# A change to a kernel

A Trainium2 kernel in raw Bass. Each change is traced through the code before it is run; then its result is given, and at the end why.

## The inputs

From the reference program:

~~~python
D_MODEL = 1024
BATCH = 1
SEQ = 256
DEPTH = 2
HEAD_DIM = 64
ROPE_THETA = 500000.0
ROPE_DIM = HEAD_DIM // 4
NORM_EPS = 1e-6
Q_BLOCK = 128
NEG = -1e30
D_FF = 4 * D_MODEL
A_HEADS = 4
A_NOPE = HEAD_DIM - ROPE_DIM
A_VDIM = HEAD_DIM
A_KV_RANK = 128
IDX_HEADS = 4
IDX_DIM = 32
IDX_ROPE = IDX_DIM // 4
DSA_TOPK = 256
B_WIDTH = 256
S5_GROUP = 16
S5_GROUPS = B_WIDTH // S5_GROUP
S5_STATE = 64
S5_DT_MIN = 1e-3
S5_DT_MAX = 1e-1
C_HEADS = 8
C_KV_HEADS = 2
C_GROUP = C_HEADS // C_KV_HEADS
CMP_BLOCK = 32
CMP_STRIDE = 16
SEL_BLOCK = 64
SEL_TOPN = 16
SEL_FORCE = 1e9
WINDOW = 512
D_MIX = A_HEADS * A_VDIM + B_WIDTH + C_HEADS * HEAD_DIM
IN_SIZES = (
    A_HEADS * HEAD_DIM,
    A_KV_RANK,
    ROPE_DIM,
    IDX_HEADS * IDX_DIM,
    IDX_DIM,
    IDX_HEADS,
    B_WIDTH,
    C_HEADS * HEAD_DIM,
    6 * C_KV_HEADS * HEAD_DIM,
    3 * C_HEADS,
)
N_IN = sum(IN_SIZES)
kernel_name = "hybrid_dsa_s5_nsa_parallel_heads"
~~~

The reference program's inputs, by name, type and shape:

~~~text
x: float32 [1, 256, 1024]
positions: int32 [1, 256]
ln1_g: float32 [2, 1024]
w_in: float32 [2, 1024, 2124]
kv_norm_g: float32 [2, 128]
w_uk: float32 [2, 128, 4, 48]
w_uv: float32 [2, 128, 4, 64]
s5_lambda_re: float32 [2, 16, 64]
s5_lambda_im: float32 [2, 16, 64]
s5_log_step: float32 [2, 16]
s5_b_re: float32 [2, 16, 64, 16]
s5_b_im: float32 [2, 16, 64, 16]
s5_c_re: float32 [2, 16, 16, 64]
s5_c_im: float32 [2, 16, 16, 64]
s5_d: float32 [2, 16, 16]
s5_glu_w: float32 [2, 256, 256]
s5_glu_b: float32 [2, 256]
cmp_pos_k: float32 [2, 32, 64]
cmp_pos_v: float32 [2, 32, 64]
cmp_k_w1: float32 [2, 2048, 64]
cmp_k_w2: float32 [2, 64, 64]
cmp_v_w1: float32 [2, 2048, 64]
cmp_v_w2: float32 [2, 64, 64]
gain_a: float32 [2, 256]
gain_b: float32 [2, 256]
gain_c: float32 [2, 512]
w_out: float32 [2, 1024, 1024]
ln2_g: float32 [2, 1024]
w_up: float32 [2, 1024, 4096]
w_down: float32 [2, 4096, 1024]
final_g: float32 [1024]
~~~

## The kernel

This version passes the check below. Parts that the changes do not touch are left out, as marked.

~~~python
from contextlib import ExitStack
import numpy as np
import concourse.bass as bass
from concourse import mybir
F32 = mybir.dt.float32
F32R = mybir.dt.float32r
I32 = mybir.dt.int32
ALU = mybir.AluOpType
ACT = mybir.ActivationFunctionType
AX = mybir.AxisListType
PART = 128
D_MODEL = 1024
SEQ = 256
DEPTH = 2
TT = SEQ // PART
KB = D_MODEL // PART
D_FF = 4 * D_MODEL
EPS = 1e-6
NEG = -1e30
HD = 64
# ... lines 21 to 28 left out
PAIRS = S5_G // 2
CQ = 8
NC = SEQ // CQ
C_HEADS, C_KV, C_GRP = 8, 2, 4
# ... lines 33 to 49 left out
N_IN = O_GT + 3 * C_HEADS
RING = 4
PIECE = 1024
TILES = [(O_CQ - 512, 512), (0, O_CQ - 512), (O_CQ, 512), (O_KC, 512), (O_KC + 512, N_IN - O_KC - 512)]
P_IN = 4 * len(TILES)
P_OUT = 8
CHUNK = 512
CHUNKS = D_FF // CHUNK
PIECES = P_IN + P_OUT + 8 * CHUNKS
P_UP0 = P_IN + P_OUT
assert PIECES % RING == 0 and DEPTH == 2
def up_at(c):
    return P_UP0 + (8 * c - 4 if c else 0)
def down_at(c):
    return P_UP0 + min(8 * c + 8, 8 * CHUNKS - 4)
# ... lines 65 to 74 left out
    def __init__(self, sem, per, seed=0):
        self.sem, self.per, self.seed, self.made = sem, per, seed, 0
    def by(self, ins, n=1):
        ins.then_inc(self.sem, n)
        self.made += n
        return ins
    def at(self, layer, k):
        return layer * self.per + (self.seed + k)
class Steps:
    def __init__(self, eng, sem):
        self.eng, self.sem, self.n = eng, sem, 0
# ... lines 86 to 92 left out
def trunk(nc, x_in, positions, ln1_g, w_in, kv_norm_g, w_uk, w_uv, s5_lambda_re, s5_lambda_im,
          s5_log_step, s5_b_re, s5_b_im, s5_c_re, s5_c_im, s5_d, s5_glu_w, s5_glu_b, cmp_pos_k,
          cmp_pos_v, cmp_k_w1, cmp_k_w2, cmp_v_w1, cmp_v_w2, gain_a, gain_b, gain_c, w_out, ln2_g,
          w_up, w_down, final_g, out):
    ctx = ExitStack()
    with ctx:
        def sb(name, shape, dt=F32):
            return ctx.enter_context(nc.sbuf_tensor(name, shape, dt))
        def sig(name, per, seed=0):
            return Signal(ctx.enter_context(nc.semaphore(name)), per, seed)
# ... lines 103 to 110 left out
        cqr = sb("cqr", [PART, TT, C_HEADS * HD])
# ... lines 112 to 124 left out
        x = sb("x", [PART, TT, D_MODEL])
# ... lines 126 to 128 left out
        proj = sb("proj", [PART, TT, N_IN])
        projf = proj[:].rearrange("p t n -> p (t n)")
        z_relu = projf[:, 0:4 * SEQ]
        z_sq = projf[:, 4 * SEQ:8 * SEQ]
        o_sq = projf[:, 0:KB * SEQ].rearrange("p (k t) -> p k t", k=KB)
# ... lines 134 to 142 left out
        half_neg = sb("half_neg", [PART, 8])
# ... lines 144 to 153 left out
        vcol = sb("vcol", [PART, DEPTH, 85])
# ... lines 155 to 158 left out
        vrow_a = proj[0:40, 1, 0:DEPTH * PART].rearrange("p (l n) -> p l n", l=DEPTH)
        vrow_b = proj[0:45, 1, DEPTH * PART:2 * DEPTH * PART].rearrange("p (l n) -> p l n", l=DEPTH)
        step_rows = proj[32:40, 1, 2 * DEPTH * PART:2 * DEPTH * PART + 2 * DEPTH].rearrange("p (l g) -> p l g", l=DEPTH)
# ... lines 162 to 167 left out
        sp = sb("sp", [PART, 24, PAIRS])
# ... lines 169 to 175 left out
        ct = sb("ct", [PART, DEPTH, 2, PAIRS, 16])
        tab_zone = sb("tab_zone", [PART, 8 * SEQ])
        bp = tab_zone[:].rearrange("p (j i s h) -> p j i s h", j=PAIRS, i=2, s=CQ)
# ... lines 179 to 183 left out
        r1 = sb("r1", [PART, TT])
        r2 = sb("r2", [PART, TT])
        rkv = sb("rkv", [PART, TT])
        rg = sb("rg", [PART, 6])
        stat = sb("stat", [PART, 16])
# ... lines 189 to 195 left out
        iqr = sb("iqr", [PART, TT, PART])
        ikr = sb("ikr", [PART, TT, 4, I_DIM])
        cn = sb("cn", [PART, TT, A_RANK])
        ak = sb("ak", [PART, TT, A_HEADS, HD])
        av = sb("av", [PART, TT, A_HEADS, PART])
        vpad = sb("vpad", [PART, TT, 2, C_KV, 192])
        cx = dtmp[:, 0:2, :].rearrange("p v (q g n) -> p v q g n", q=16, g=C_KV)
        gk = sb("gk", [HD, 2, C_KV, 16])
        gt = sb("gt", [HD, 3, 2 * C_KV * 16])
        gvr = sb("gvr", [HD, C_HEADS, 16])
        kbd = sb("kbd", [PART, C_KV, 16])
        w2d = sb("w2d", [HD, PART])
        pc, pc2 = (cprob[:, i, :].rearrange("p (t h n) -> p t h n", t=TT, h=C_HEADS)
# ... lines 209 to 214 stand in the diff
        abias = isc
        ex = tab_zone[:, 0:3 * 384].rearrange("p (b n) -> p b n", b=3)
        sc = tab_zone[:, 3 * 384:5 * 384].rearrange("p (b n) -> p b n", b=2)
        pT = ptmp[:].rearrange("p b n -> p (b n)")[:, 0:2 * 384].rearrange("p (b n) -> p b n", b=2)
        pn = dtmp[:, 0:3].rearrange("p b n -> p (b n)")[:, 0:3 * 384].rearrange("p (b n) -> p b n", b=3)
        nmx = sb("nmx", [PART, 2, TT])
        sm = sb("sm", [PART, 3, TT])
        cf = sb("cf", [PART, 2, TT])
        ys = dtmp[:, 4, :]
        yg = dtmp[:, 5, :]
        yt = yz[:, 0, :]
        y2 = yz[:, 1, :]
        rk_hbm = [nc.dram_tensor(f"rk_hbm{i}", (PART, 2, PART), F32).ap() for i in range(DEPTH)]
        pb = [ctx.enter_context(nc.psum_tensor(f"pb{i}", [PART, 512], F32)) for i in range(8)]
# ... lines 229 to 235 left out
        raw_in = [sig(f"raw_in{i}", 16 * PIECES // RING) for i in range(RING)]
        hi_made = sig("hi_made", PIECES)
        lo_made = sig("lo_made", PIECES, RING)
        used = sig("used", PIECES, RING)
        x_new = sig("x_new", 16, 3)
# ... lines 241 to 243 left out
        sq_sum = sig("sq_sum", 5)
        r_made = sig("r_made", 5)
# ... lines 246 to 254 left out
        fg_in = sig("fg_in", 0)
# ... lines 256 to 316 left out
        yk_sb = sig("yk_sb", 1)
        yk_half = sig("yk_half", 1)
        y_sq = sig("y_sq", 1)
        y_in = sig("y_in", 1)
        y_th = sig("y_th", 1)
        y_g = sig("y_g", 1)
        glu_ps = sig("glu_ps", 1)
        glu_th = sig("glu_th", 1)
        b_made = sig("b_made", 1)
        osq = sig("osq", 2)
        st_ps = sig("st_ps", 2)
        c_open = sig("c_open", 1)
        relu_sb = sig("relu_sb", CHUNKS)
        zsq_sb = sig("zsq_sb", CHUNKS)
# ... lines 331 to 336 stand in the diff
        a_steps = ctx.enter_context(nc.semaphore("a_steps"))
        p_steps = ctx.enter_context(nc.semaphore("p_steps"))
        units = []
        for b in range(4):
            for h in (2 * b, 2 * b + 1):
                for br in range(2):
                    units.append(("C", h, br, b))
        for h in range(A_HEADS):
            units.append(("A", h, 0, h // 2))
        def load_b(eng, lyr, s):
            for i, bsrc in enumerate((s5_b_re, s5_b_im)):
                eng.dma_start(braw[:, i], bsrc[lyr].rearrange("(j g) p h -> (g p) j h", g=2)).then_inc(s.sem, 16)
        def load_c(eng, lyr):
            for i, csrc in enumerate((s5_c_re, s5_c_im)):
# ... lines 351 to 353 left out
        def load_params(eng, lyr, s):
            loads = []
            def ld(dst, src):
                loads.append(eng.dma_start(dst, src).then_inc(s.sem, 16))
# ... lines 358 to 382 left out
        def _(sp):
            sp.dma_start(step_rows, s5_log_step.rearrange("l (j g) -> j l g", g=2)).then_inc(step_row.sem, 16)
            sp.dma_start(vrow_a[0:8], ln1_g.rearrange("l (k p) -> k l p", p=PART)).then_inc(rows_a.sem, 16)
            sp.dma_start(vrow_a[8:16], s5_lambda_re.rearrange("l (j g) p -> j l (g p)", g=2)).then_inc(rows_a.sem, 16)
            sp.dma_start(vrow_a[16:24], s5_lambda_im.rearrange("l (j g) p -> j l (g p)", g=2)).then_inc(rows_a.sem, 16)
            sp.dma_start(vrow_a[24:32], ln2_g.rearrange("l (k p) -> k l p", p=PART)).then_inc(rows_a.sem, 16)
            sp.dma_start(pos_i[:], positions.rearrange("o (t p) -> p (o t)", p=PART)).then_inc(pos_loaded.sem, 16)
            def first_pieces(lyr, before):
                c0, w = TILES[0]
                for q in range(RING):
                    before(q)
                    raw_in[q].by(sp.dma_start(raw[:, q, 0:2 * w].rearrange("p (k n) -> p k n", k=2),
# ... lines 395 to 397 left out
            for r, src in ((0, gain_a), (2, gain_b), (4, gain_c), (8, kv_norm_g), (9, s5_glu_b)):
                n = src.shape[1] // PART
                sp.dma_start(vrow_b[r:r + n], src.rearrange("l (k p) -> k l p", p=PART)).then_inc(rows_b.sem, 16)
            sp.dma_start(vrow_b[11:13], s5_d.rearrange("l (k g) h -> k l (g h)", k=2)).then_inc(rows_b.sem, 16)
            for r, src in ((13, cmp_pos_k), (29, cmp_pos_v)):
                sp.dma_start(vrow_b[r:r + 16], src.rearrange("l (q r) d -> q l (r d)", r=2)).then_inc(rows_b.sem, 16)
            load_c(sp, 0)
            load_params(sp, 0, params0)
            for L in range(DEPTH):
                def piece(n, dst, src):
                    sp.wait_ge(lo_made.sem, lo_made.at(L, n + 1 - RING))
                    raw_in[n % RING].by(sp.dma_start(dst, src), 16)
                w_l = w_in[L].rearrange("(k p) n -> p k n", p=PART)
                n = RING
                for c0, w in TILES[1:]:
                    for q in range(4):
# ... lines 414 to 416 left out
                        if n == 11:
                            sp.wait_ge(tile_sb.sem, tile_sb.at(L, 1))
                            for t in range(TT):
                                for q in range(4):
                                    sp.dma_start(uc[32 * q + 16 * t:32 * q + 16 * t + 16],
                                                 proj[:, t, O_U + 64 * q:O_U + 64 * q + 64]).then_inc(uc_in.sem, 16)
                        if n == 16 and L < DEPTH - 1:
                            sp.wait_ge(ct_ps.sem, ct_ps.at(L, 1))
                            load_c(sp, L + 1)
                wo_l = w_out[L].rearrange("(k p) n -> p k n", p=PART)
                for half, _, qs, _ in OUT:
                    for q in qs:
                        piece(n, raw[:, n % RING, :].rearrange("p (k n) -> p k n", k=2),
                              wo_l[:, 2 * q:2 * q + 2, half * 512:half * 512 + 512])
                        n += 1
                        if n == 24:
                            sp.wait_ge(rk_sb.sem, rk_sb.at(L, 1))
                            sp.dma_start(rk_hbm[L], rk).then_inc(rk_out.sem, 16)
                            sp.wait_ge(rk_out.sem, rk_out.at(L, 16))
                            rows = rk_hbm[L].rearrange("(g i) j n -> i j g n", i=16)
                            for s in range(CQ):
                                for j in range(2):
                                    sp.dma_start(tk[16 * s:16 * s + 16, 8 * j:8 * j + 8, s:CQ, :].rearrange("p g s o -> p g (s o)"),
                                                 rows[:, j, :, 0:PART - 16 * s]).then_inc(tk_in.sem, 8 * 2)
                        if n == 26:
                            sp.wait_ge(yb_sb.sem, yb_sb.at(L, 1))
                            for t in range(TT):
                                for g in range(4):
                                    sp.dma_start(ytok[:, t, 64 * g:64 * g + 64],
                                                 yc[32 * g + 16 * t:32 * g + 16 * t + 16].rearrange("p s q o -> p s (q o)"))\
                                        .then_inc(yt_in.sem, 16)
                up_l = w_up[L].rearrange("(k p) n -> p k n", p=PART)
                down_l = w_down[L].rearrange("(f p) n -> p f n", p=PART)
                def up(c):
                    for q in range(4):
                        piece(up_at(c) + q, raw[:, q, :].rearrange("p (k n) -> p k n", k=2),
                              up_l[:, 2 * q:2 * q + 2, c * CHUNK:(c + 1) * CHUNK])
                def down(c):
                    for q in range(4):
                        piece(down_at(c) + q, raw[:, q, :], down_l[:, c * 4 + q, :])
                up(0)
# ... lines 458 to 472 stand in the diff
            step(pool.memset(ident[:], 0.0))
            def select(t, pattern, op, fill, base, mul):
                step(pool.affine_select(out=t, in_=t, compare_op=op, fill=fill, base=base,
                                        pattern=pattern, channel_multiplier=mul))
            ident_made.by(pool.affine_select(out=ident[:], in_=ident[:], compare_op=ALU.not_equal, fill=1.0, base=0,
                                             pattern=[[-1, PART]], channel_multiplier=1))
            for i in range(HALF):
                m = pool.memset(freq[:, i:i + 1], float(np.float32(THETA ** (-(2.0 * i) / ROT))))
            for i in range(I_HALF):
                m = pool.memset(freq[:, HALF + i:HALF + i + 1], float(np.float32(THETA ** (-(2.0 * i) / (2 * I_HALF)))))
            freq_set.by(m)
            def tt(o, a, b, op, wait=True):
                step(pool.tensor_tensor(o, a, b, op), wait)
            def ts(o, a, s1, s2, op0, op1=ALU.bypass):
                pool.nop(nofuse=True)
                step(pool.tensor_scalar(o, a, s1, s2, op0, op1) if s2 is not None
                     else pool.tensor_scalar(o, a, s1, None, op0))
            def cmul(oc, os, ac, as_, bc, bs, t, t2):
# ... lines 491 to 495 left out
                return pool.tensor_tensor(os, os, t2, ALU.add)
            big = [ptmp[:].rearrange("p b n -> p (b n)"), yz[:].rearrange("p b n -> p (b n)")]
            W = [t.rearrange("p (j s h) -> p j s h", j=PAIRS, s=CQ) for t in big]
            def prep(occ):
                lr, li = lam[0][:, occ], lam[1][:, occ]
                S = lambda i: sp[:, i, :]
# ... lines 502 to 504 left out
                ts(S(3), S(2), 1.0 / PI2, MAGIC, ALU.mult, ALU.add)
                ts(S(3), S(3), -MAGIC, None, ALU.add)
                for c in (C1, C2, C3):
                    ts(S(4), S(3), c, None, ALU.mult)
                    tt(S(2), S(2), S(4), ALU.subtract)
                ts(S(2), S(2), 3.1415925, -3.1415925, ALU.min, ALU.max)
                ts(S(4), S(2), PI2 / 4, PI2, ALU.is_gt, ALU.mult)
                ts(S(3), S(2), PI2 / 4, None, ALU.add)
# ... lines 513 to 515 left out
                den_s5.by(pool.tensor_tensor(S(7), S(5), S(6), ALU.add))
# ... lines 517 to 520 left out
                ts(S(11), S(11), -1.0, None, ALU.add)
                tt(S(13), S(11), lr, ALU.mult)
                tt(S(14), S(12), li, ALU.mult)
                tt(S(13), S(13), S(14), ALU.add)
# ... lines 525 to 530 left out
                zr = S(13).unsqueeze(2).to_broadcast([PART, PAIRS, 16])
                zi = S(15).unsqueeze(2).to_broadcast([PART, PAIRS, 16])
                T = [t[:, 0:16 * PAIRS].rearrange("p (j h) -> p j h", j=PAIRS) for t in big]
                for i, op in ((0, ALU.subtract), (1, ALU.add)):
# ... lines 535 to 543 left out
            def prep_inputs(occ):
                S = lambda i: sp[:, i, :]
# ... lines 546 to 551 left out
                for n in (1, 2, 4):
                    tt(pmag[:, :, n + 1:2 * n + 1], pmag[:, :, 1:n + 1],
                       pmag[:, :, n:n + 1].to_broadcast([PART, PAIRS, n]), ALU.mult, False)
# ... lines 555 to 557 left out
                A = [pa[:, i, :, CQ:0:-1].unsqueeze(3).to_broadcast([PART, PAIRS, CQ, 16]) for i in range(2)]
                B = [bb[:, i].unsqueeze(2).to_broadcast([PART, PAIRS, CQ, 16]) for i in range(2)]
                prep_w.by(cmul(bp[:, :, 0], bp[:, :, 1], A[0], A[1], B[0], B[1], *W))
            def double(e, n, m):
                w = [e[:, i, :, n:n + 1].to_broadcast([PART, PAIRS, m]) for i in range(2)]
# ... lines 563 to 565 left out
            def prep_outputs(occ):
# ... lines 567 to 571 left out
                step(pool.tensor_copy(dec[:, :, 1:NC], pmag[:, :, CQ:CQ + 1].to_broadcast([PART, PAIRS, NC - 1])))
# ... lines 573 to 578 left out
                A = [pa[:, i, :, 0:CQ].unsqueeze(3).to_broadcast([PART, PAIRS, CQ, 16]) for i in range(2)]
                B = [ct[:, occ, i].unsqueeze(2).to_broadcast([PART, PAIRS, CQ, 16]) for i in range(2)]
# ... lines 581 to 584 left out
                tt(ca[:, :, 0], ca[:, :, 0], W[0], ALU.add, False)
                prep_c.by(pool.tensor_tensor(ca[:, :, 1], ca[:, :, 1], W[1], ALU.subtract))
            def rstd(L, k, o, ss, n, scale=1.0):
                pool.wait_ge(sq_sum.sem, sq_sum.at(L, k))
                w = o.shape[1]
                mean = pst[:, 4 * (k - 1):4 * (k - 1) + w]
                ts(mean, ss, scale / n, EPS, ALU.mult, ALU.add)
                r_made.by(pool.tensor_tensor(o, mean, half_neg[:, 0:w], ALU.pow))
# ... lines 593 to 608 left out
            rstd(0, 1, r1[:], stat[:, 0:2], D_MODEL)
            prep_inputs(0)
            for L in range(DEPTH):
                rstd(L, 2, rkv[:], stat[:, 2:4], A_RANK)
# ... lines 613 to 620 left out
                for u in range(UNITS):
# ... lines 622 to 624 left out
                    for t, (a, b) in enumerate(((0, PART), (PART, 384))):
                        m = pool.tensor_tensor(pn[:, u % 3, a:b], ex[:, u % 3, a:b],
                                               cf[:, u % 2, t:t + 1].to_broadcast([PART, b - a]), ALU.mult)
                        if t == 0:
                            step(m, False)
                    pn_sb.by(m)
                    if u in (3, 7, 11, 15):
                        lo_out(20 + u // 4)
                rstd(L, 3, rg[:, 2:6], stat[:, 6:10], 1.0)
                rstd(L, 4, rg[:, 0:2], stat[:, 4:6], 1.0)
                rstd(L, 5, r2[:], stat[:, 10:12], D_MODEL)
                if L < DEPTH - 1:
                    pool.wait_ge(h_lo_made.sem, h_lo_made.at(L, 24))
                    pool.wait_ge(h_hi_made.sem, h_hi_made.at(L, 24))
                    load_b(pool, L + 1, first)
                    load_params(pool, L + 1, params)
# ... lines 641 to 647 stand in the diff
            def s5_exp(occ):
                step_s5.by(act.activation(sp[:, 0, :], lam[2][:, occ], ACT.Exp))
                act.wait_ge(lrs_s5.sem, lrs_s5.at(occ, 1))
                mag_s5.by(act.activation(sp[:, 1, :], sp[:, 21, :], ACT.Exp))
            def s5_trig(occ):
                act.wait_ge(den_s5.sem, den_s5.at(occ, 1))
                step(act.activation(sp[:, 8, :], sp[:, 2, :], ACT.Sin))
                trig_s5.by(act.activation(sp[:, 9, :], sp[:, 3, :], ACT.Sin))
            def h_parts(L, stage, gains, ks=range(KB)):
                for k in ks:
                    act.wait_ge(xT_ps.sem, xT_ps.at(L, (4 if stage == 2 else 0) + k // 2 + 1))
                    h_hi_made.by(act.activation(h_hi[:, k, :], xT_rows(k, stage),
                                                ACT.Copy, scale=gains[:, k:k + 1]))
            def hi(L, n):
                act.wait_ge(raw_in[n % RING].sem, raw_in[n % RING].at(L, 16 * (n // RING + 1)))
                act.wait_ge(used.sem, used.at(L, n + 1 - RING))
                hi_made.by(act.activation(w_hi[:, n % RING, 0:width(n)], raw[:, n % RING, 0:width(n)], ACT.Copy))
            def sums(L, c, s):
                for t in range(TT):
                    m = act.activation(projf[:, 0:D_MODEL], x[:, t, :], ACT.Square, accum_out=stat[:, c + t:c + t + 1])
                    if t < TT - 1:
                        step(m)
                s(m)
# ... lines 671 to 675 left out
            def vectors(i, src, a, b):
                act.wait_ge(vec_ps.sem, i)
                vec_sb.by(act.activation(vcol[:, :, a:b], src[:, 0:DEPTH * (b - a)].rearrange("p (l n) -> p l n", l=DEPTH),
# ... lines 679 to 682 left out
            for L in range(DEPTH):
# ... lines 684 to 690 left out
                sums(L, 0, sq_sum.by)
                for n in range(6, 8):
                    hi(L, n)
                def tile_out(i):
                    c0, w = TILES[i]
                    act.wait_ge(used.sem, used.at(L, 4 * i + 4))
                    for t in range(TT):
                        src = pb[4 + 2 * (i % 2) + t][:, 0:w]
                        dst = proj[:, t, c0:c0 + w]
                        if c0 == O_CQ:
                            src = src.rearrange("p (g j d) -> p g j d", g=2, d=HD)
                            dst = dst.rearrange("p (j g d) -> p g j d", g=2, d=HD)
                        m = act.activation(dst, src, ACT.Copy, scale=r1[:, t:t + 1])
# ... lines 704 to 708 left out
                act.wait_ge(r_made.sem, r_made.at(L, 1))
# ... lines 710 to 727 left out
                for t in range(TT):
                    m = act.activation(cn[:, t, :], proj[:, t, O_CKV:O_CKV + A_RANK], ACT.Square,
                                       accum_out=stat[:, 2 + t:3 + t])
                    if t < TT - 1:
                        step(m, False)
                sq_sum.by(m)
# ... lines 734 to 752 left out
                if L < DEPTH - 1:
# ... lines 754 to 756 left out
                q_copied.by(act.activation(cqr[:], proj[:, :, O_CQ:O_CQ + 512], ACT.Copy))
# ... lines 758 to 764 left out
                def transposed(i):
# ... lines 766 to 784 left out
                    else:
                        for g in range(2):
                            dst = kT[:, :, g, :] if what == 5 else akT[:, g::2, :]
                            m = act.activation(dst, src[:].rearrange("p (b n) -> p b n", b=2), ACT.Copy,
# ... lines 789 to 793 left out
                gate_in.by(act.activation(gate[:], proj[:, :, O_GT:O_GT + 24], ACT.Tanh, scale=0.5))
# ... lines 795 to 810 left out
                for br, o in ((0, O_VS), (1, O_VW)):
                    step(act.activation(vpad[:, :, br, :, 64:128],
                                        proj[:, :, o:o + 128].rearrange("p t (g d) -> p t g d", g=2), ACT.Copy), False)
                def split(first, count):
                    for k in K_ORDER[first:first + count]:
                        m = act.activation(o_sq[:, k, :], out_rows(k), ACT.Square)
# ... lines 817 to 822 left out
                for i in range(UNITS + 3):
                    if i < UNITS:
# ... lines 825 to 827 left out
                        step(act.activation(ex[:, i % 3, 0:PART], sc[:, i % 2, 0:PART], ACT.Exp, scale=-1.0,
                                            bias=nmx[:, i % 2, 0:1], accum_out=sm[:, i % 3, 0:1]), False)
                        e_sb.by(act.activation(ex[:, i % 3, PART:384], sc[:, i % 2, PART:384], ACT.Exp, scale=-1.0,
                                               bias=nmx[:, i % 2, 1:2], accum_out=sm[:, i % 3, 1:2]))
# ... lines 832 to 841 left out
                    if i == 4:
                        act.wait_ge(y_ps.sem, y_ps.at(L, 1))
                        y_sq.by(act.activation(yt, pb[7][:], ACT.Square, scale=0.044715 ** 0.5))
# ... lines 845 to 882 left out
                for i in range(2):
                    act.wait_ge(st_ps.sem, st_ps.at(L, i + 1))
                    a, b = ((6, 10), (4, 6))[i]
                    sq_sum.by(act.activation(stat[:, a:b], pb[7][:, a:b], ACT.Copy))
# ... lines 887 to 889 left out
                sums(L, 10, sq_sum.by)
                def relu(c):
                    par = c % 2
                    act.wait_ge(used.sem, used.at(L, up_at(c) + 4))
# ... lines 894 to 901 left out
                    hi(L, n)
                act.wait_ge(sq_sum.sem, sq_sum.at(L, 5))
                relu(0)
                for n in range(down_at(0), down_at(0) + 4):
                    hi(L, n)
                relu(1)
                for c in range(2, CHUNKS):
                    if L < DEPTH - 1 and c == 2:
                        s5_exp(L + 1)
                    if L < DEPTH - 1 and c == 3:
                        s5_trig(L + 1)
                    for n in range(up_at(c), up_at(c) + 8):
                        hi(L, n)
# ... lines 915 to 922 stand in the diff
            def tt(o, a, b, op, wait=True):
                step(dve.tensor_tensor(o, a, b, op), wait)
            def ts(o, a, s1, s2, op0, op1=ALU.bypass, wait=True):
                step(dve.tensor_scalar(o, a, s1, s2, op0, op1) if s2 is not None
                     else dve.tensor_scalar(o, a, s1, None, op0), wait)
            def stt(o, a, s, b, op0, op1):
                return dve.scalar_tensor_tensor(out=o, in0=a, scalar=s, in1=b, op0=op0, op1=op1)
            dve.memset(nmx[:], 0.0).then_inc(lo_made.sem, RING)
            for t, v in ((half_neg, -0.5), (cmask, 0.0), (mask8, 1.0), (mhalf, 1.0), (mquart, 1.0),
                         (bd, 0.0), (ez, 0.0), (tk, 0.0), (cadd, 0.0), (cone, 1.0), (inv, 1.0 / 256)):
                m = dve.memset(t[:], v)
            zeros.by(m)
            dve.wait_ge(step_row.sem, 16)
            step_put.by(dve.tensor_copy(vrow_a[32:40].rearrange("p l (g n) -> p l g n", g=2),
                                        step_rows.unsqueeze(3).to_broadcast([8, DEPTH, 2, HD])))
# ... lines 938 to 941 left out
            tt(ang[:], pos_f[:].unsqueeze(2).to_broadcast([PART, TT, nf]),
               freq[:].unsqueeze(1).to_broadcast([PART, TT, nf]), ALU.mult)
            ts(ang3[:], ang[:], 1.0 / PI2, MAGIC, ALU.mult, ALU.add)
            ts(ang3[:], ang3[:], -MAGIC, None, ALU.add)
            for c in (C1, C2, C3):
                ts(ang2[:], ang3[:], c, None, ALU.mult)
                tt(ang[:], ang[:], ang2[:], ALU.subtract)
            ts(ang[:], ang[:], 3.1415925, -3.1415925, ALU.min, ALU.max)
            ts(ang2[:], ang[:], PI2 / 4, PI2, ALU.is_gt, ALU.mult)
            ts(ang3[:], ang[:], PI2 / 4, None, ALU.add)
# ... lines 952 to 956 left out
            step(dve.tensor_reduce(m16[:], ident[:].rearrange("p (g o) -> p o g", g=8), AX.X, ALU.add))
# ... lines 958 to 960 left out
            for cos_t, sin_t, a, n in ((rc, rs, 0, HALF), (ric, ris, HALF, I_HALF)):
                for d in range(2):
                    step(dve.tensor_copy(cos_t[:, :, d * n:(d + 1) * n], ang[:, :, a:a + n]))
                ts(sin_t[:, :, 0:n], ang2[:, :, a:a + n], -1.0, None, ALU.mult)
                step(dve.tensor_copy(sin_t[:, :, n:2 * n], ang2[:, :, a:a + n]))
            def den(occ):
                dve.wait_ge(den_s5.sem, den_s5.at(occ, 1))
                rden_s5.by(dve.reciprocal(sp[:, 10, :], sp[:, 7, :]))
            dve.wait_ge(x_loaded.sem, 16)
            dve.memset(cf[:], 0.0).then_inc(x_new.sem, 3)
            def rope(o, src, heads, cos_t, sin_t, n):
                m = 2 * n
                c4 = cos_t[:].unsqueeze(2).to_broadcast([PART, TT, heads, m])
                s4 = sin_t[:].unsqueeze(2).to_broadcast([PART, TT, heads, m])
# ... lines 975 to 982 left out
            for L in range(DEPTH):
# ... lines 984 to 987 left out
                def h_rest(base, gains, src_of, order=range(KB), first=0, count=KB):
                    for i in range(first, first + count):
                        k = order[i]
                        dve.wait_ge(h_hi_made.sem, h_hi_made.at(L, base + (i | 1) + 1))
                        h_lo_made.by(stt(h_lo[:, k, :], src_of(k), gains[:, k:k + 1],
# ... lines 993 to 1002 left out
                ts(glb[:, L], glb[:, L], 0.5, None, ALU.mult)
# ... lines 1004 to 1007 left out
                def s5_states():
# ... lines 1009 to 1012 left out
                    c2, s2 = (t.unsqueeze(1).to_broadcast([PART, 2, SEQ]) for t in (c, s))
# ... lines 1014 to 1018 left out
                    tt(P[2][:, 0], P[0][:, 0], P[1][:, 1], ALU.add, False)
                    tt(P[2][:, 1], P[0][:, 1], P[1][:, 0], ALU.subtract)
                    d = dec[:].rearrange("p j c -> p (j c)")
                    for i in range(2):
                        step(dve.tensor_tensor_scan(P[3][:, i], d, P[2][:, i], 0.0, ALU.mult, ALU.add), i == 1)
# ... lines 1024 to 1026 left out
                    for g in range(2):
                        h = slice(64 * g, 64 * g + 64)
                        step(dve.tensor_tensor(ez[h, 0, :, g, 1:NC], Q[0][h, 0], Q[1][h, 1], ALU.subtract), False)
                        m = dve.tensor_tensor(ez[h, 1, :, g, 1:NC], Q[1][h, 0], Q[0][h, 1], ALU.add)
# ... lines 1031 to 1034 left out
                def s5_lags():
# ... lines 1036 to 1038 left out
                    for j in range(2):
                        m = stt(rk[:, j, 0:16], m16[:], s5d[:, L, j:j + 1], src[:, j, 0:16], ALU.mult, ALU.add)
# ... lines 1041 to 1044 left out
                step(dve.tensor_copy(iqr[:], proj[:, :, O_IQ:O_IQ + PART]))
                step(dve.tensor_copy(ikr[:], proj[:, :, O_IK:O_IK + I_DIM].unsqueeze(2).to_broadcast(
                    [PART, TT, 4, I_DIM])))
                A, B = rope(None, heads_of(proj, O_IQ, 4, I_DIM)[:, :, :, 0:2 * I_HALF], 4, ric, ris, I_HALF)
                tt(heads_of(iqr, 0, 4, I_DIM)[:, :, :, 0:2 * I_HALF], A, B, ALU.add)
                A, B = rope(None, heads_of(proj, O_IK, 1, I_DIM)[:, :, :, 0:2 * I_HALF], 1, ric, ris, I_HALF)
                roped.by(dve.tensor_tensor(ikr[:, :, :, 0:2 * I_HALF],
                                           A.to_broadcast([PART, TT, 4, 2 * I_HALF]),
                                           B.to_broadcast([PART, TT, 4, 2 * I_HALF]), ALU.add))
                dve.wait_ge(roped.sem, roped.at(L, 1))
                A, B = rope(None, heads_of(proj, O_AQ, 4, HD)[:, :, :, 0:ROT], 4, rc, rs, HALF)
                tt(heads_of(proj, O_AQ, 4, HD)[:, :, :, 0:ROT], A, B, ALU.add)
                A, B = rope(None, heads_of(proj, O_KR, 1, ROT), 1, rc, rs, HALF)
                roped.by(dve.tensor_tensor(ak[:, :, :, 0:ROT], A.to_broadcast([PART, TT, 4, ROT]),
                                           B.to_broadcast([PART, TT, 4, ROT]), ALU.add))
# ... lines 1060 to 1062 left out
                dve.wait_ge(r_made.sem, r_made.at(L, 2))
                for t in range(TT):
                    m = dve.tensor_scalar(cn[:, t, :], proj[:, t, O_CKV:O_CKV + A_RANK], rkv[:, t:t + 1], None, ALU.mult)
# ... lines 1066 to 1069 left out
                for o in (O_KS, O_KW):
                    v = heads_of(proj, o, 2, HD)[:, :, :, 0:ROT]
                    A, B = rope(None, v, 2, rc, rs, HALF)
                    m = dve.tensor_tensor(v, A, B, ALU.add)
# ... lines 1074 to 1079 left out
                A, B = rope(None, heads_of(proj, O_CQ, 8, HD)[:, :, :, 0:ROT], 8, rc, rs, HALF)
                roped.by(dve.tensor_tensor(heads_of(cqr, 0, 8, HD)[:, :, :, 0:ROT], A, B, ALU.add))
                dve.wait_ge(roped.sem, roped.at(L, 4))
                s5_states()
                ts(cs[:, 3, 0:8].rearrange("p (t h) -> p t h", t=TT), proj[:, :, O_IW:O_IW + 4],
                   I_HEADS ** -0.5, None, ALU.mult)
                for h in range(I_HEADS):
                    dve.wait_ge(rel_sb.sem, rel_sb.at(L, h + 1))
                    for t, (a, b) in enumerate(((0, PART), (PART, 384))):
                        if h == 0:
                            ts(isc[:, a:b], rel[:, 0, a:b], cs[:, 3, 4 * t:4 * t + 1], None, ALU.mult, wait=t == 1)
                        else:
                            step(stt(isc[:, a:b], rel[:, h, a:b], cs[:, 3, 4 * t + h:4 * t + h + 1], isc[:, a:b],
                                     ALU.mult, ALU.add), t == 1)
                tt(isc, isc, cmask[:], ALU.add)
                dve.wait_ge(qk_sb.sem, qk_sb.at(L, 1))
                step(dve.memset(cx[:, :, :, :, N_CMP:16], 0.0), False)
                for kv in range(2):
                    for g in range(C_KV):
                        src = kvc[:, kv, g, :].rearrange("p (n q) -> p q n", q=8)
                        for qh in range(2):
                            m = dve.tensor_tensor(
                                cx[:, kv, 8 * qh:8 * qh + 8, g, 0:N_CMP], src[:, :, qh:qh + N_CMP],
                                posT[:, L, kv, 8 * qh:8 * qh + 8].unsqueeze(2).to_broadcast([PART, 8, N_CMP]), ALU.add)
# ... lines 1104 to 1115 left out
                def a_mask():
                    step.all()
                    ts(isc, isc, -2e38, NEG, ALU.is_gt, ALU.mult)
                    abias_sb.by(dve.tensor_tensor(abias[:], isc, cmask[:], ALU.add))
                    dve.wait_ge(abias_sb.sem, abias_sb.at(L, 1))
                def y_cube():
                    dve.wait_ge(y_sq.sem, y_sq.at(L, 1))
                    y_in.by(stt(y2, yt, 1.0, pb[7][:], ALU.add, ALU.mult))
                def y_gelu():
                    dve.wait_ge(y_th.sem, y_th.at(L, 1))
                    y_g.by(stt(ys, y2, 1.0, pb[7][:], ALU.add, ALU.mult))
# ... lines 1127 to 1129 left out
                def y_glu():
                    dve.wait_ge(yk_half.sem, yk_half.at(L, 1))
                    dve.wait_ge(glu_th.sem, glu_th.at(L, 1))
                    b_made.by(stt(yg, y2, 1.0, yt, ALU.add, ALU.mult))
                def c_open1():
# ... lines 1135 to 1137 left out
                    ts(gt[:, 1, :], gt[:, 1, :], 0.044715, 1.0, ALU.mult, ALU.add)
                    tanh_in.by(dve.tensor_tensor(gt[:, 1, :], gt[:, 1, :], gt[:, 0, :], ALU.mult))
                    ts(gt[:, 0, :], gt[:, 0, :], 0.5, None, ALU.mult, wait=False)
                def c_gelu():
                    step.all()
                    dve.wait_ge(tanh_c.sem, tanh_c.at(L, 1))
                    step(stt(gt[:, 1, :], gt[:, 2, :], 1.0, gt[:, 0, :], ALU.add, ALU.mult))
                    gv = gt[:, 1, 32:64].rearrange("p (g n) -> p g n", g=2)
                    step(dve.tensor_copy(gk[:, 0, :, :], gt[:, 1, 0:32].rearrange("p (g n) -> p g n", g=2)), False)
                    gelu_c.by(dve.tensor_copy(gvr[:].rearrange("p (g h) n -> p g h n", g=2),
                                              gv.unsqueeze(2).to_broadcast([HD, 2, 4, 16])))
                def c_keys():
                    dve.wait_ge(c2_ps.sem, c2_ps.at(L, 1))
                    tt(kbd[:], pb[4][:, 0:32].rearrange("p (g n) -> p g n", g=2),
                       mhalf[:].unsqueeze(2).to_broadcast([PART, 2, 16]), ALU.mult, False)
                    c2_sb.by(dve.tensor_tensor(vbd[:], pb[4][:, HD:2 * HD].unsqueeze(1).to_broadcast([PART, 8, HD]),
                                               mask8[:].unsqueeze(2).to_broadcast([PART, 8, HD]), ALU.mult))
                p2 = pc2[:].rearrange("p t h n -> p (t h) n")
                def c_max():
                    dve.wait_ge(cs_ps.sem, cs_ps.at(L, 1))
                    for t in range(TT):
                        step(stt(pc2[:, t], pb[4][:, t * PART:(t + 1) * PART].rearrange("p (h n) -> p h n", h=8), HD ** -0.5,
                                 cadd[:, t, :].unsqueeze(1).to_broadcast([PART, 8, 16]), ALU.mult, ALU.add), t == 1)
                    step(dve.tensor_reduce(cs[:, 0, :], p2, AX.X, ALU.max))
                    cs_max.by(dve.tensor_tensor(p2, p2, cs[:, 0, :].unsqueeze(2).to_broadcast([PART, 16, 16]), ALU.subtract))
                def c_probs():
                    dve.wait_ge(cs_exp.sem, cs_exp.at(L, 1))
                    step(dve.tensor_reduce(cs[:, 1, :], p2, AX.X, ALU.add))
# ... lines 1166 to 1170 left out
                    tt(p2, p2, cs[:, 1, :].unsqueeze(2).to_broadcast([PART, 16, 16]), ALU.mult)
                    for t in range(TT):
                        m = dve.tensor_tensor(pc[:, t].rearrange("p (g j) n -> p j g n", g=2),
                                              pc2[:, t].rearrange("p (j g) n -> p j g n", g=2),
                                              cone[:, t, :].unsqueeze(1).unsqueeze(1).to_broadcast([PART, 4, 2, 16]), ALU.mult)
# ... lines 1176 to 1179 left out
                gate_sb.by(dve.tensor_scalar(gate[:], gate[:], 0.5, 0.5, ALU.mult, ALU.add))
# ... lines 1181 to 1190 left out
                for i in range(UNITS + 1):
                    if i < UNITS:
# ... lines 1193 to 1198 left out
                        for t, (a, b) in enumerate(((0, PART), (PART, 384))):
                            m = dve.tensor_tensor_reduce(sc[:, i % 2, a:b], pb[i % 2][:, a:b], mask[:, a:b],
                                                         -(HD ** -0.5), 3e38, ALU.add, ALU.min,
# ... lines 1202 to 1219 left out
                dve.wait_ge(r_made.sem, r_made.at(L, 3))
                last = {}
                for s, (half, g, _, banks) in enumerate(OUT):
                    dve.wait_ge(used.sem, used.at(L, OUT_DONE[s]))
                    if g == 0:
                        dve.wait_ge(r_made.sem, r_made.at(L, 4))
                    if half in last:
                        dve.wait_ge(x_new.sem, x_new.at(L, 2 * last[half] + 2))
                    for t in range(TT):
                        dst = x[:, t, half * 512:(half + 1) * 512]
                        x_new.by(stt(dst, pb[banks[t]][:], rg[:, 2 * g + t:2 * g + t + 1], dst,
                                     ALU.mult, ALU.add))
                    last[half] = s
# ... lines 1233 to 1246 left out
                for n in range(up_at(1), up_at(1) + 4):
                    lo(n)
                square(0)
                for n in range(down_at(0), down_at(0) + 4):
                    lo(n)
                square(1)
                for c in range(2, CHUNKS):
                    if L < DEPTH - 1 and c == 3:
                        den(L + 1)
                    for n in range(up_at(c), up_at(c) + 8):
                        lo(n)
                    square(c)
                for n in range(down_at(CHUNKS - 1), PIECES):
# ... lines 1260 to 1278 stand in the diff
            pe.wait_ge(ident_made.sem, 1)
            def mm(o, l, r, start, stop):
                return pe.matmul(o, l, r, start=start, stop=stop, skip_group_check=True)
            def mm3(o, lh, ll, rh, rl, start, stop):
                mm(o, lh, rh, start, False)
                mm(o, ll, rh, False, False)
                return mm(o, lh, rl, False, stop)
            pe.wait_ge(rows_a.sem, 16 * 4)
            pe.wait_ge(step_put.sem, 1)
            for lyr in range(DEPTH):
                m = pe.transpose(pb[6][:, lyr * 40:lyr * 40 + 40], vrow_a[:, lyr, :], ident[0:40, 0:40])
            vec_ps.by(m)
            for L in range(DEPTH):
                def ready(n):
                    pe.wait_ge(lo_made.sem, lo_made.at(L, n + 1))
                def transpose_x(k_new, stage):
                    for b in range(4):
                        if L == 0 and stage == 0:
                            pe.wait_ge(x_loaded.sem, 16)
                        elif b % 2 == 0:
                            pe.wait_ge(x_new.sem, x_new.at(L, k_new - 2 + b))
# ... lines 1300 to 1305 left out
                def tile(i, halfway=None):
# ... lines 1307 to 1309 left out
                    for q in range(4):
                        n = 4 * i + q
                        ready(n)
# ... lines 1313 to 1322 left out
                        used.by(m)
# ... lines 1324 to 1326 left out
                if L == 0:
                    pe.wait_ge(rows_b.sem, 16 * 8)
                    for lyr in range(DEPTH):
# ... lines 1330 to 1380 left out
                if L < DEPTH - 1:
# ... lines 1382 to 1398 left out
                qk(0, [cols(proj, O_KC), cols(proj, O_VC)])
# ... lines 1400 to 1409 left out
                qk(1, [cols(proj, O_KS), cols(proj, O_KW)])
                pe.wait_ge(roped.sem, roped.at(L, 4))
                pe.wait_ge(rel_sb.sem, rel_sb.at(L, 2))
                qk(2, [cols(cqr, 0), cols(cqr, PART)])
                qk(3, [cols(cqr, 2 * PART), cols(cqr, 3 * PART)])
                pe.wait_ge(cT_sb.sem, cT_sb.at(L, 1))
                pe.wait_ge(xs_read.sem, xs_read.at(L, 1))
                if L < DEPTH - 1:
# ... lines 1418 to 1421 left out
                qk(4, [cols(proj, O_CQ), cols(proj, O_CQ + PART)])
                qk(5, [cols(proj, O_CQ + 2 * PART), cols(proj, O_CQ + 3 * PART)])
# ... lines 1424 to 1426 left out
                def a_queries():
                    pe.wait_ge(tanh_in.sem, tanh_in.at(L, 1))
                    qk(7, [cols(proj, 0), cols(proj, PART)])
# ... lines 1430 to 1543 left out
                for s, (half, g, qs, banks) in enumerate(OUT):
                    if s >= 3:
                        pe.wait_ge(x_new.sem, x_new.at(L, 2 * (s - 2)))
                    pe.wait_ge(h_lo_made.sem, h_lo_made.at(L, (10, 14, 14, 14, 16, 16)[s]))
                    for q in qs:
                        ready(n)
# ... lines 1550 to 1557 left out
                        used.by(m)
                        n += 1
                    if s == 0:
                        pe.wait_ge(osq.sem, osq.at(L, 2))
                        pe.wait_ge(sq_sum.sem, sq_sum.at(L, 3))
                        sums_of((0,))
                transpose_x(12, 2)
                def up(c):
                    if c >= 2:
                        pe.wait_ge(relu_sb.sem, relu_sb.at(L, c - 1))
                    for q in range(4):
                        ready(up_at(c) + q)
# ... lines 1570 to 1578 left out
                        used.by(m)
                def down_mm(c, f, t, half, stop):
                    tok = slice(t * PART, (t + 1) * PART)
                    return mm3(pb[4 + 2 * t + half][:], z_hi[:, c % 2, f, tok], z_lo[:, c % 2, f, tok],
                               w_hi[:, f, half * 512:(half + 1) * 512], w_lo[:, f, half * 512:(half + 1) * 512],
                               c == 0 and f == 0, stop)
                def down(c):
                    pe.wait_ge(zlo_sb.sem, zlo_sb.at(L, c + 1))
                    for f in range(4):
                        ready(down_at(c) + f)
                        for t in range(TT):
                            for half in range(2):
                                m = down_mm(c, f, t, half, False)
                        used.by(m)
                up(0)
                for c in range(1, CHUNKS):
# ... lines 1595 to 1600 stand in the diff
                            ready(PIECES - 4 + f)
                        for t in range(TT):
                            m = down_mm(CHUNKS - 1, f, t, half, f == 3)
                        if half == 1:
                            used.by(m)
                    if half == 0:
                        down_ps.by(m)
                if L < DEPTH - 1:
                    pe.wait_ge(params.sem, 16 * N_PARAMS)
_INS = ["x", "positions", "ln1_g", "w_in", "kv_norm_g", "w_uk", "w_uv", "s5_lambda_re", "s5_lambda_im",
        "s5_log_step", "s5_b_re", "s5_b_im", "s5_c_re", "s5_c_im", "s5_d", "s5_glu_w", "s5_glu_b",
        "cmp_pos_k", "cmp_pos_v", "cmp_k_w1", "cmp_k_w2", "cmp_v_w1", "cmp_v_w2", "gain_a", "gain_b",
        "gain_c", "w_out", "ln2_g", "w_up", "w_down", "final_g"]
def kernel(**inputs):
# ... lines 1615 to 1622 left out
    out = nc.dram_tensor("out", (1, SEQ, D_MODEL), F32, kind="ExternalOutput").ap()
# ... lines 1624 to 1626 left out
~~~

## The check

Each version is built for the chip and then run in the instruction-level simulator with its race detector on. The run must end, and the outputs must be finite and agree with the reference within bounds. A version can fail by a data race, a semaphore race, a deadlock, NaN or inf, wrong values, a read of memory that it has not written, or a refusal by the build. The simulator fills memory that was never written with NaN and refuses most reads of bytes that still belong to an earlier tile.

## Change 1, to the kernel above

~~~diff
--- before.py
+++ after.py
@@ -209,6 +209,8 @@
                    for i in range(2))
         cs = sb("cs", [PART, 4, TT * C_HEADS])
         pcT = cprob[:, 2, :]
+        fg = tab_zone[:, 0:D_MODEL]
+        tail = sb("tail", [PART, 8])
         gate = sb("gate", [PART, TT, 3 * C_HEADS])
         isc = dtmp[:, 3, 0:384]
         top8 = sb("top8", [PART, 16])
@@ -331,6 +333,9 @@
         zhi_sb = sig("zhi_sb", CHUNKS)
         zlo_sb = sig("zlo_sb", CHUNKS)
         down_ps = sig("down_ps", 1)
+        tail_ps = sig("tail_ps", 0)
+        tail_sq = sig("tail_sq", 0)
+        tail_r = sig("tail_r", 0)
         fin_x = sig("fin_x", 0)
         stored = sig("stored", 0)
         v_steps = ctx.enter_context(nc.semaphore("v_steps"))
@@ -458,15 +463,15 @@
                 for c in range(1, CHUNKS):
                     up(c)
                     down(c - 1)
+                    if L == DEPTH - 1 and c == 1:
+                        sp.dma_start(fg, final_g.rearrange("(o d) -> o d", o=1).to_broadcast([PART, D_MODEL])).then_inc(fg_in.sem, 16)
                 down(CHUNKS - 1)
                 if L < DEPTH - 1:
                     first_pieces(L + 1, lambda q: sp.wait_ge(lo_made.sem, lo_made.at(L, PIECES + q + 1 - RING)))
-            sp.wait_ge(x_new.sem, x_new.at(DEPTH, 0))
-            sp.dma_start(proj[:, 1, 0:D_MODEL], final_g.rearrange("(o d) -> o d", o=1).to_broadcast([PART, D_MODEL])).then_inc(fg_in.sem, 16)
             for t in range(TT):
-                sp.wait_ge(fin_x.sem, t + 1)
-                sp.dma_start(out[0, t * PART:(t + 1) * PART, :], x[:, t, :]).then_inc(stored.sem, 16)
-            sp.wait_ge(stored.sem, 16 * TT)
+                sp.wait_ge(fin_x.sem, 2 * t + 1)
+                sp.dma_start(out[0, t * PART:(t + 1) * PART, 0:512], x[:, t, 0:512]).then_inc(stored.sem, 16)
+            sp.wait_ge(stored.sem, 16 * 2 * TT)
         @block.gpsimd
         def _(pool):
             step = Steps(pool, p_steps)
@@ -641,7 +646,14 @@
                     prep(L + 1)
                     prep_inputs(L + 1)
                     prep_outputs(L + 1)
-                rstd(L + 1, 1, r1[:], stat[:, 0:2], D_MODEL)
+                if L < DEPTH - 1:
+                    rstd(L + 1, 1, r1[:], stat[:, 0:2], D_MODEL)
+            for t in range(TT):
+                pool.wait_ge(tail_sq.sem, 2 * t + 2)
+                mean = tail[:, 4 + t:5 + t]
+                tt(mean, tail[:, 2 * t:2 * t + 1], tail[:, 2 * t + 1:2 * t + 2], ALU.add)
+                ts(mean, mean, 1.0 / D_MODEL, EPS, ALU.mult, ALU.add)
+                pool.tensor_tensor(r1[:, t:t + 1], mean, half_neg[:, 0:1], ALU.pow).then_inc(tail_r.sem, 1)
         @block.scalar
         def _(act):
             step = Steps(act, a_steps)
@@ -915,8 +927,14 @@
                     relu(c)
                 for n in range(down_at(CHUNKS - 1), PIECES):
                     hi(L, n)
-            act.wait_ge(x_new.sem, x_new.at(DEPTH, 0))
-            sums(DEPTH, 0, sq_sum.by)
+            for t in range(TT):
+                for half in range(2):
+                    act.wait_ge(x_new.sem, x_new.at(DEPTH - 1, 12 + 2 * t + half + 1))
+                    act.activation(projf[:, (2 * t + half) * 512:(2 * t + half + 1) * 512], x[:, t, half * 512:(half + 1) * 512], ACT.Square,
+                                   accum_out=tail[:, 2 * t + half:2 * t + half + 1]).then_inc(tail_sq.sem, 1)
+            for t in range(TT):
+                act.wait_ge(fin_x.sem, 2 * t + 2)
+                act.dma_start(out[0, t * PART:(t + 1) * PART, 512:1024], x[:, t, 512:1024]).then_inc(stored.sem, 16)
         @block.vector
         def _(dve):
             step = Steps(dve, v_steps)
@@ -1260,19 +1278,33 @@
                     lo(n)
                 dve.wait_ge(r_made.sem, r_made.at(L, 5))
                 tt(r2[:], r2[:], r2[:], ALU.mult)
+                if L < DEPTH - 1:
+                    for half in range(2):
+                        if half == 0:
+                            dve.wait_ge(down_ps.sem, down_ps.at(L, 1))
+                        else:
+                            dve.wait_ge(used.sem, used.at(L, PIECES))
+                        for t in range(TT):
+                            dst = x[:, t, half * 512:(half + 1) * 512]
+                            x_new.by(stt(dst, pb[4 + 2 * t + half][:], r2[:, t:t + 1], dst, ALU.mult, ALU.add))
+            def scaled(t):
+                dve.wait_ge(tail_r.sem, t + 1)
+                if t == 0:
+                    dve.wait_ge(fg_in.sem, 16)
                 for half in range(2):
-                    if half == 0:
-                        dve.wait_ge(down_ps.sem, down_ps.at(L, 1))
-                    else:
-                        dve.wait_ge(used.sem, used.at(L, PIECES))
-                    for t in range(TT):
-                        dst = x[:, t, half * 512:(half + 1) * 512]
-                        x_new.by(stt(dst, pb[4 + 2 * t + half][:], r2[:, t:t + 1], dst, ALU.mult, ALU.add))
-            dve.wait_ge(fg_in.sem, 16)
-            dve.wait_ge(r_made.sem, r_made.at(DEPTH, 1))
+                    dst = x[:, t, half * 512:(half + 1) * 512]
+                    stt(dst, dst, r1[:, t:t + 1], fg[:, half * 512:(half + 1) * 512], ALU.mult, ALU.mult)\
+                        .then_inc(fin_x.sem, 1)
             for t in range(TT):
-                stt(x[:, t, :], x[:, t, :], r1[:, t:t + 1], proj[:, 1, 0:D_MODEL], ALU.mult, ALU.mult)\
-                    .then_inc(fin_x.sem, 1)
+                for half in range(2):
+                    dve.wait_ge(tail_ps.sem, 2 * t + half + 1)
+                    dst = x[:, t, half * 512:(half + 1) * 512]
+                    x_new.by(stt(dst, pb[4 + 2 * t + half][:], r2[:, t:t + 1], dst, ALU.mult, ALU.add))
+                    if (t, half) == (1, 0):
+                        dve.wait_ge(x_new.sem, x_new.at(DEPTH - 1, 14))
+                        scaled(0)
+            dve.wait_ge(x_new.sem, x_new.at(DEPTH, 0))
+            scaled(1)
         @block.tensor
         def _(pe):
             pe.nop().then_inc(used.sem, RING)
@@ -1595,6 +1627,15 @@
                     up(c)
                     down(c - 1)
                 pe.wait_ge(zlo_sb.sem, zlo_sb.at(L, CHUNKS))
+                if L == DEPTH - 1:
+                    for t in range(TT):
+                        for half in range(2):
+                            for f in range(4):
+                                if (t, half) == (0, 0):
+                                    ready(PIECES - 4 + f)
+                                m = down_mm(CHUNKS - 1, f, t, half, f == 3)
+                            tail_ps.by(m)
+                    break
                 for half in range(2):
                     for f in range(4):
                         if half == 0:
~~~

### Trace

1. Hunks in the diff's order.
- Buffers: `fg` names `tab_zone[:, 0:1024]`, and `tail` is a new [128, 8] fp32 tile.
- Semaphores: `tail_ps`, `tail_sq`, `tail_r`.
- SP: `fg` is loaded in the last layer at c == 1. The outputs go out as left halves, and the final wait is 64.
- Pool: the last-layer `rstd(L + 1, 1, ...)` goes. A per-t pow writes `r1[:, t:t+1]`.
- ACT: four half-row Squares go into `projf[:, 0:2048]` and `tail[:, 0:4]`, then two output DMAs.
- DVE: the last residual becomes t-major on `tail_ps`, with `scaled(0)` and `scaled(1)`.
- PE: the last down is t, half, f over banks 4, 5, 6, 7, then `break`.

2. `fg` against other users of `tab_zone`. Its columns 0:1024 lie under `bp` and under `ex` (columns 0:1152). Can a late read of `ex` or `bp` meet the DMA? SP issues it after `down(0)`, whose last piece is n = down_at(0)+3 = P_UP0+11. `piece` waits for `lo_made.at(1, P_UP0+8)`, so the low part of piece P_UP0+7 is made. On DVE that is `for n in range(up_at(1), up_at(1) + 4): lo(n)`, since up_at(1) = P_UP0+4. It stands after the OUT loop, which waits for `used` from PE and `r_made.at(L, 3)` and `(L, 4)` from Pool. Pool issues those after all its `pn` multiplies. The lines that carry `pn_sb` to PE are left out, but OUT consumes attention results made from `pn`. The attention reads of `ex`, and the reads of `bp` before them, are therefore behind the DMA.

3. Does the MLP itself keep z or h data in `tab_zone`? The definitions of `z_hi`, `z_lo`, `h_hi` and `h_lo` are left out. In layer 0, `prep_inputs(1)` writes all of `bp`, which is 8·2·8·16 = 2048 columns, the whole zone. Its values follow `s5_exp(L + 1)` at c == 2, while chunks 3 to 7 still use h and z. In the passing kernel those operands cannot lie there, and layer 1 has the same MLP. Layer 1 has no prep either, because those calls stand under `L < DEPTH - 1`. The `fg` load is safe on the printed lines.

4. The `fg` read. `scaled(0)` waits for `fg_in` at 16, one DMA of 16, before either half is read; `scaled(1)` follows in the same stream. The Trainium skill says that the full 16 means all data has landed. The old destination `proj[:, 1, 0:1024]` has no reader left.

5. PE tail. CHUNKS = 8, so down_at(7) = P_UP0+60 = PIECES-4. For (0,0), `ready(PIECES - 4 + f)` waits for lo_made PIECES-3 to PIECES; the other three passes reuse the same four slots. `start` is c == 0 and f == 0, false for c = 7, so accumulation goes on in each bank. Each bank gets f = 0..3 once, with stop at f = 3. `m` is the last matmul of the bank, and `tail_ps` takes 1, 2, 3, 4 for banks 4, 5, 6, 7. DVE reads bank 4 after 1 while PE writes bank 5: different banks, so no collision. The last trip is bank 7 at 4.

6. The `break` also drops four `used` increments. Who waits for them? ACT's `hi(PIECES-1)` asks for `used.at(1, PIECES-4)`, reached by down(6), whose pieces are P_UP0+56..59. The DVE wait for `used.at(L, PIECES)` now stands under `L < DEPTH - 1`. `down_ps` has its only printed waiter there too. The `params` wait skipped by the break was already conditional on layer 0. There is no hang.

7. DVE counts. `x_new.at(1, k)` = 16 + 3 + k. OUT gives 12 per layer; the tail gives 13 for (0,0), 14 for (0,1), 15 for (1,0), 16 for (1,1). ACT asks for `12 + 2 * t + half + 1` = 13, 14, 15, 16, the same order. `x_new.at(DEPTH, 0)` = 35 = at(1, 16). All increments come from DVE, a strict FIFO by the Trainium skill's ScalarE/VectorE queue rule, so each wait has one meaning.

8. DVE read-after-write. The Trainium skill warns that the DRAIN does not make a same-engine read safe. `scaled(0)` reads `x[:, 0, :]` just written; DVE first waits for `x_new.at(DEPTH - 1, 14)`. `scaled(1)` is preceded by the wait for 35. `r2` is written by `tt(r2...)` through `step` with wait true, as before. The two `stt` in `scaled` touch disjoint halves.

9. Does the in-place write of `x[:, 0, :]` overtake ACT's Square? `scaled(0)` waits for `tail_r` 1. Pool raises it after `tail_sq` 2, which ACT raises at the ends of Squares (0,0) and (0,1). For t = 1: `tail_r` 2, `tail_sq` 4, both right-row Squares done. The cycle question: `scaled(0)` sits before DVE's (1,1), yet its chain needs only x_new 13 and 14, already issued. No cycle.

10. ACT scratch. The Squares write projf 0:512, 512:1024, 1024:1536, 1536:2048, over `z_relu` and `z_sq`. The row holds 2·2124 = 4248 columns. Could a z reader be late? PE waits for `zlo_sb.at(L, CHUNKS)` before the tail, then tail_ps, DVE, x_new, ACT. The low part is made from the finished square and its high part, so z reads precede this chain. The body of `square` is left out; nothing printed contradicts it. The four destinations are disjoint, so no ACT write-after-write arises among the four Squares.

11. Pool tail. `tail[:, 2t]` and `tail[:, 2t+1]` are written by `accum_out` before `tail_sq` 2t+2. Columns 4 and 5 are written by Pool before its own reads, each through a waiting `step`, and `ts` also issues a nop. For t = 0, ACT may write column 2 meanwhile, which is other bytes. The same `accum_out` form rewrites `stat` in each layer with no printed clearing, so it overwrites. The mean is (s0+s1)/1024 + 1e-6 and pow -0.5 gives rstd; `half_neg[:, 0:1]` matches [128, 1]. All operands are in SBUF, which GpSimd may touch.

12. `r1` is rewritten by column. The layer-1 readers on ACT precede the tail Squares and their `tail_sq`; their own uses led through the projection copies into all later work. DVE reads column 0 in `scaled(0)` and Pool writes column 1 for t = 1: separate words. The dropped `rstd(2, 1)` had `sums(DEPTH, 0)` as its producer and `r_made.at(DEPTH, 1)` as its waiter; all three are removed together. Layer 0 still runs `rstd(1, 1)`.

13. Output. `fin_x` goes 1 to 4 in DVE order. SP takes 1 and 3 for the left halves, ACT takes 2 and 4 for the right. During SP's read of x[:, 0, 0:512], DVE writes only other columns. `stored` gets 4·16 = 64, and SP waits for 64, a total that no subset of the four DMAs can meet, although two queues share it. ACT is a legal HWDGE issuer. The four destinations tile the 256 x 1024 output.

14. Resources. `tail` adds 32 bytes per partition and `fg` adds none. Three semaphores join a list whose total cannot be formed from the printed lines; the hardware has 256.

15. Weighing. No fault was met. The riskiest new access is the early `fg` write into `tab_zone`; it closes on `piece`'s `lo_made` wait, which lies after DVE's OUT loop. Second is in-place scaling against ACT's Square, closed by `dve.wait_ge(tail_r.sem, t + 1)`. The remaining doubt lies in left-out aliases and the space total. The forecast is a pass.

Verdict before the run: it passes the check (chance of passing: 90 in 100).

### Result

The version passed the check. It also gave the right result on a Trainium2 chip.

## Why change 1 passed

A near version failed with a data race:

~~~text
RaceCondition: Single-core race (core 0)
WRITE(cqr) without proper synchronization with prior op READ(h_lo) which is PE instruction #2736, but this WRITE is only synchronized with PE instructions through #2724. The current op is SDMA packets on HWDGE queue of SP (qSPDynamicHW) engines 0,1,2,3,4,5,6,7,8,9,10,11,12,13,14,15 (#227 on engine 0).
Prior Instruction I-7153 :  PE Matmult out=[dt.float32@pb3_set+256:[[512, 128], [1, 256]]] in=[dt.float32r@h_lo_set:[[2048, 128], [1, 256]], dt.float32r@w_hi_set+384:[[4096, 128], [1, 128]]] start_tensor_calc=False stop_tensor_calc=False tile_size=(128, 128) tile_position=(0, 0) 
[cut]
~~~

From that version to this one:

~~~diff
--- before.py
+++ after.py
@@ -210,5 +210,5 @@
         cs = sb("cs", [PART, 4, TT * C_HEADS])
         pcT = cprob[:, 2, :]
-        fg = cqr[:].rearrange("p t n -> p (t n)")
+        fg = tab_zone[:, 0:D_MODEL]
         tail = sb("tail", [PART, 8])
         gate = sb("gate", [PART, TT, 3 * C_HEADS])
@@ -931,5 +931,5 @@
                 for half in range(2):
                     act.wait_ge(x_new.sem, x_new.at(DEPTH - 1, 12 + 2 * t + half + 1))
-                    act.activation(projf[:, half * 512:(half + 1) * 512], x[:, t, half * 512:(half + 1) * 512], ACT.Square,
+                    act.activation(projf[:, (2 * t + half) * 512:(2 * t + half + 1) * 512], x[:, t, half * 512:(half + 1) * 512], ACT.Square,
                                    accum_out=tail[:, 2 * t + half:2 * t + half + 1]).then_inc(tail_sq.sem, 1)
             for t in range(TT):
~~~

The riskiest access is the early load of `final_g` into `fg`, issued in the last layer at `c == 1`, while PE is still in the MLP. SP's last wait before it, in `piece` for P_UP0+11, asks only for `lo_made.at(L, P_UP0 + 8)`. That puts attention in the past, but not the `up` matmuls of chunk 1 and later, which go on reading the h operands.

The line that keeps it right is `fg = tab_zone[:, 0:D_MODEL]`. The near version had `fg = cqr[:].rearrange("p t n -> p (t n)")`. Its message names a write of `cqr` by an SP DMA against PE #2736 reading `h_lo`, with PE ordered only through #2724. So those bytes also serve as `h_lo`. The matmul writes `pb3` from `w_hi` at offset 384, likely an `up` matmul; the message does not name the chunk. The alias declaration is left out. The other line that differs, the `projf` scratch of ACT's Squares, is no part of this message, which is about an SP DMA and PE.

`tab_zone` carries `bp`, `ex` and `sc`. In layer 0 `prep_inputs(L + 1)` rewrites all 2048 of its columns during the MLP, so no live MLP operand can lie there. In the last layer no prep runs, and `scaled` waits for `fg_in`.

The deciding rule, from the code and the message, is that the old bytes of a DMA destination must have no reader on another engine beyond what its issuer's waits up to then cover. The chip run passed too.

The trace in hindsight. Steps 2 and 3 decided it: step 2 orders the load after attention, step 3 rules out MLP operands in `tab_zone`. Step 2's "are therefore behind the DMA" is misworded and false if read literally: the `ex` and `bp` reads come ahead of it, as its own chain shows, and that conclusion stands. The recounts hold: P_UP0+11 as the last piece, P_UP0+8 in the wait, `x_new` 35 at the end, 64 on `stored`, 4248 columns. Step 2 leaned on left-out `pn_sb` lines, step 10 on the hidden `square`, and step 11 on the hidden body of `Steps`. The pass of the check, build and simulator together, settles, for this version, the alias doubt and the space doubt of steps 14 and 15.

To carry over. When a DMA is moved earlier into a reused buffer, find which engine's reads the issuer's waits up to then really cover, then check every alias of those bytes for readers later than that point; here waiting on weight pieces covered attention but not the MLP's h operands.
